# A change to a kernel

A Trainium2 kernel in raw Bass. Each change is traced through the code before it is run; then its result is given, and at the end why.

## The inputs

From the reference program:

~~~python
D_MODEL = 1024
BATCH = 1
SEQ = 128
DEPTH = 2
DEC_BATCH = 1
DEC_SEQ = 256
PAST_LEN = 128
GRID_W = 64
N_MIXERS = 2
N_CONV_LAYERS = (DEPTH + 1) // 2
N_DN_LAYERS = DEPTH // 2
D_FF = 2816
CONV_WIDTH = 31
DN_HEADS = 8
DN_DK = 128
DN_DV = 128
DN_QK = DN_HEADS * DN_DK
DN_VD = DN_HEADS * DN_DV
DN_PROJ = 2 * DN_QK + 2 * DN_VD + 4 * DN_HEADS
DN_SHORT_CONV = 3
DN_CHUNK = 64
N_MOD = 9
DEEPNORM_ALPHA = (2.0 * DEPTH) ** 0.25
DEEPNORM_BETA = (8.0 * DEPTH) ** -0.25
LN_EPS = 1e-5
kernel_name = "hybrid_conv_deltanet_flow_step"
_drawn_inputs = setup_inputs
def setup_inputs(seed: int = 0) -> dict:
    key = jax.random.key(seed)
    ks = jax.random.split(key, 32)
    f32 = jnp.float32
    nrm = lambda i, shape, s: jax.random.normal(ks[i], shape, f32) * s
    d = D_MODEL
    dt = jnp.exp(jax.random.uniform(ks[24], (N_DN_LAYERS, 2, DN_HEADS), f32, np.log(1e-3), np.log(1e-1)))
    return {
        "x_prompt": nrm(0, (BATCH, SEQ, d), 1.0),
        "x_sample": nrm(1, (DEC_BATCH, DEC_SEQ, d), 1.0),
        "state_delta": nrm(2, (DEC_BATCH, N_DN_LAYERS, 2, DN_HEADS, DN_DK, DN_DV), 0.3),
        "c": nrm(3, (DEC_BATCH, d), 1.0),
        "c_ctx": nrm(4, (d,), 1.0),
        "w_mod": nrm(5, (DEPTH, d, N_MOD * d), 0.5 * d ** -0.5),
        "b_mod": nrm(6, (DEPTH, N_MOD * d), 0.02),
        "ln_g": 1.0 + nrm(7, (DEPTH, 3, d), 0.02),
        "ln_b": nrm(8, (DEPTH, 3, d), 0.02),
        "ffn_w_in": nrm(9, (DEPTH, 2, d, 2 * D_FF), d ** -0.5),
        "ffn_w_out": nrm(10, (DEPTH, 2, D_FF, d), DEEPNORM_BETA * D_FF ** -0.5),
        "cv_w1": nrm(11, (N_CONV_LAYERS, d, 2 * d), d ** -0.5),
        "cv_b1": nrm(12, (N_CONV_LAYERS, 2 * d), 0.02),
        "cv_dw": nrm(13, (N_CONV_LAYERS, CONV_WIDTH, d), CONV_WIDTH ** -0.5),
        "cv_dwb": nrm(14, (N_CONV_LAYERS, d), 0.02),
        "cv_ln_g": 1.0 + nrm(15, (N_CONV_LAYERS, d), 0.02),
        "cv_ln_b": nrm(16, (N_CONV_LAYERS, d), 0.02),
        "cv_w2": nrm(17, (N_CONV_LAYERS, d, d), DEEPNORM_BETA * d ** -0.5),
        "cv_b2": nrm(18, (N_CONV_LAYERS, d), 0.02),
        "dn_w_in": nrm(19, (N_DN_LAYERS, d, DN_PROJ), d ** -0.5),
        "dn_conv": nrm(20, (N_DN_LAYERS, DN_SHORT_CONV, 2 * DN_QK + DN_VD), DN_SHORT_CONV ** -0.5),
        "dn_a_log": jnp.log(jax.random.uniform(ks[21], (N_DN_LAYERS, 2, DN_HEADS), f32, 1.0, 16.0)),
        "dn_dt_bias": jnp.log(jnp.expm1(dt)),
        "dn_norm_g": 1.0 + nrm(22, (N_DN_LAYERS, DN_DV), 0.02),
        "dn_w_out": nrm(23, (N_DN_LAYERS, DN_VD, d), DEEPNORM_BETA * DN_VD ** -0.5),
    }
def setup_inputs(seed=0):
    import zlib
    import numpy as np
    out = dict(_drawn_inputs(seed))
    spreads = {}
    factors = {'cv_b1': 8.0,
     'cv_dwb': 8.0,
     'cv_ln_g': 31.196,
     'cv_ln_b': 30.938,
     'cv_b2': 8.0,
     'dn_norm_g': 58.929}
    for name, (base, spread) in spreads.items():
        noise = np.random.default_rng([zlib.crc32(name.encode()), seed]).standard_normal(out[name].shape)
        drawn = base * np.exp(spread * noise) if base else spread * noise
        out[name] = __import__('jax').numpy.asarray(drawn.astype(out[name].dtype))
    for name, factor in factors.items():
        out[name] = (out[name] * factor).astype(out[name].dtype)
    return out
~~~

## The kernel

This version passes the check below. Parts that the changes do not touch are left out, as marked.

~~~python
import numpy as np
import concourse.bass as bass
from concourse import mybir
F32 = mybir.dt.float32
F32R = mybir.dt.float32r
ACT = mybir.ActivationFunctionType
ALU = mybir.AluOpType
ds = bass.ds
P = 128
D = 1024
KC = D // P
DEPTH = 2
DFF = 2816
FC = DFF // P
TP, TS = 128, 256
T = TP + TS
NT = T // P
GW = 64
TAPS = 31
# ... lines 20 to 23 left out
RING = 4
# ... lines 25 to 27 left out
FFN_THIRDS = ((0, 8), (8, 15), (15, 22))
COL_BMOD = (0, P)
COL_LNG, COL_LNB = 72, P + 72
# ... lines 31 to 34 left out
MOD_FIRST = 2
# ... lines 36 to 42 left out
BASE_LEVEL = 4
BASE = 1 << BASE_LEVEL
SYSTEMS = 2 * NT * H
def program(nc, x_prompt, x_sample, state_delta, c, c_ctx, w_mod, b_mod, ln_g, ln_b, ffn_w_in, ffn_w_out,
            cv_w1, cv_b1, cv_dw, cv_dwb, cv_ln_g, cv_ln_b, cv_w2, cv_b2,
            dn_w_in, dn_conv, dn_a_log, dn_dt_bias, dn_norm_g, dn_w_out,
            y_prompt, y_sample, new_state, stages=6):
    from contextlib import ExitStack
    ctx = ExitStack()
    with ctx:
        def sb(name, shape, dt=F32, where=ctx):
            return where.enter_context(nc.sbuf_tensor(name, shape, dt))
        def sem(name):
            return ctx.enter_context(nc.semaphore(name))
# ... lines 57 to 71 left out
        ident = sb("ident", [P, P])
        mean_w = sb("mean_w", [P, P])
        eps = sb("eps", [P, 1])
        begun = sb("begun", [P, 4])
        r_sum = sb("r_sum", [P, T])
        square = sb("square", [P, 4, T])
        k_head = sb("k_head", [P, T])
        rstd = sb("rstd", [P, T])
        with ExitStack() as region:
            mod_raw = sb("mod_raw", [P, 4, D], F32, region)
# ... lines 82 to 91 left out
        with ExitStack() as region:
            act_hi = sb("act_hi", [P, FC, T], F32R, region)
            act_lo = sb("act_lo", [P, FC, T], F32R, region)
            silu_g = sb("silu_g", [P, 2, T], F32, region)
            act_full = sb("act_full", [P, 2, T], F32, region)
        with ExitStack() as region:
            x_rows = sb("x_rows", [P, NT, D], F32, region)
# ... lines 99 to 113 left out
        with ExitStack() as region:
# ... lines 115 to 142 left out
            exp_a, tot, g_col, end_decay, g_decay, tot_decay, minus_beta_g, pre, soft, pos, log_a, beta = (
                sb(n, [P, NT, 2 * H], F32, region) for n in small_names)
            ab_rows = sb("ab_rows", [4 * H, T], F32, region)
# ... lines 146 to 151 stand in the diff
        decay = square[:, 0:2, :].rearrange("p d (t c) -> p d t c", c=P)
        q_decay = square[:, 2:4, :]
        q_head = rstd
# ... lines 155 to 161 left out
        g_sel, row_sel = (of_systems(flat4(square)[:, n * 2 * T:(n + 1) * 2 * T]) for n in range(2))
# ... lines 163 to 171 left out
        flipped_rows = [flat4(tile)[0:SYSTEMS, 0:P * BASE // 2].rearrange("m (i p) -> m i p", p=P) for tile in (square, h_full)]
# ... lines 173 to 177 left out
        bank = [ctx.enter_context(nc.psum_tensor(f"bank{n}", [P, 512], F32)) for n in range(8)]
        mean_ps, var_ps = bank[4], bank[5]
        mod_ps = [bank[6][:, half * MW:(half + 1) * MW] for half in range(2)]
        mod_turned_ps = [bank[7][:, half * 2 * P:(half + 1) * 2 * P] for half in range(2)]
# ... lines 182 to 184 left out
            return bank[(0, 1, 2)[o - (KC - 3)]]
        def u_bank(k, d):
# ... lines 187 to 193 stand in the diff
        w_in = [sem(f"w_in{n}") for n in range(RING)]
        w_hi_ready = sem("w_hi_ready")
# ... lines 196 to 202 stand in the diff
        mod_ready = sem("mod_ready")
        small = sem("small")
# ... lines 205 to 207 left out
        act_lo_ready = sem("act_lo_ready")
        r_ready = sem("r_ready")
        r_scaled = sem("r_scaled")
# ... lines 211 to 221 left out
        x_ready = sem("x_ready")
# ... lines 223 to 307 left out
        conv_normed = sem("conv_normed")
        conv_act = sem("conv_act")
        conv_hi = sem("conv_hi")
# ... lines 311 to 316 stand in the diff
        y_dst = (y_prompt[0, :, :], y_sample[0, 0:P, :], y_sample[0, P:2 * P, :])
        def norm_of(s):
            return s + (s > 0)
        PE_CHUNK = KC // 2 - 1
        PE_SEQ = range(KC - 3, KC)
        PE_TAPS = [(o, tap) for o in (PE_CHUNK, *PE_SEQ) for tap in range(TAPS)]
        V_CHUNKS = [o for o in range(KC) if o != PE_CHUNK and o not in PE_SEQ]
# ... lines 324 to 330 left out
        def v_taps_done(o):
            last = len(V_CHUNKS) if o in PE_SEQ else V_CHUNKS.index(o) + 1
# ... lines 333 to 350 left out
        chunk, half_of = MOD_FIRST, [0] * (9 * DEPTH)
        for k in range(stages):
# ... lines 353 to 361 left out
            chunk += MOD_IN_NORM.get(k, 0)
        assert chunk == 9 * DEPTH
        mod_glu = range(mod_in_chunk[1], mod_conv_chunk)
# ... lines 365 to 370 stand in the diff
            return (range(0, 2), *(range(n, n + 1) for n in range(2, KC)), range(0))[q]
        @block.sync
        def _(sp):
            def load_unit(u, slot, src, chunks=8, first=False):
                if not first:
                    sp.wait_ge(w_hi_ready, u - RING + 1)
                    sp.wait_ge(w_lo_ready, u - RING + 1)
                sp.dma_start(w_raw[:, slot, 0:chunks], src).then_inc(w_in[slot], 16)
            def load_mod(g0, i, k):
                sp.wait_ge(mod_used, KC * i + (KC * g0 + k - 3))
                src = w_mod[g0 // 9, k * P:(k + 1) * P, ds(i * D + g0 % 9 * D, D)]
                sp.dma_start(mod_raw[:, k % 4], src).then_inc(mod_in[k % 4], 16)
            def ffn_in_units(s, pair, eighth=0, beside=None, first=False, which=range(4)):
                wv = ffn_of(s)[0].rearrange("(k p) m -> p k m", p=P)
                for j in range(4):
                    col = (j % 2) * DFF + (j // 2) * P
                    if j in which:
                        load_unit(UNIT0[s] + 4 * pair + j, j, wv[:, :, ds(pair * (2 * P) + col, P)], first=first)
# ... lines 389 to 391 left out
            def load_norm_slices(groups, part):
                if part == 0:
# ... lines 394 to 396 left out
                for g in groups[1:]:
                    for k in range(4 * part, 4 * part + 4):
                        load_mod(g, 0, k)
            def load_glu_slice(m):
                load_mod(mod_glu[0], m // KC, m % KC)
            def load_early(g, slices):
# ... lines 403 to 412 stand in the diff
            load_early(1, range(6, KC))
            ffn_in_units(0, 0, first=True, which=range(2, 4))
            for s in range(stages):
                u0 = UNIT0[s]
                if is_ffn[s]:
                    if s == 0:
                        for half in range(2):
                            ffn_in_units(s, half, 4 * half, 0, which=range(4 * half))
                        with sp.Fori(1, MOD_BESIDE_IN[s]) as i:
                            for half in range(2):
                                ffn_in_units(s, 2 * i + half, 4 * half, i)
                        with sp.Fori(2 * MOD_BESIDE_IN[s], FC // 2) as i:
                            ffn_in_units(s, i)
                    else:
# ... lines 427 to 430 left out
                        ffn_in_units(s, 1, 0, 0 if s in MOD_BESIDE_IN else None, which=range(2, 4))
                        if s in MOD_BESIDE_IN:
# ... lines 433 to 438 stand in the diff
                            a, b = FFN_THIRDS[q % 3]
                            load_unit(u0 + 2 * FC + 12 * i + q, q % RING, wv[:, a:b, ds(i * (4 * P) + (q // 3) * P, P)], b - a)
                elif s == 1:
                    wv = cv_w1[0].rearrange("(k p) m -> p k m", p=P)
                    def load_first(n):
                        col = n // 4 * (2 * P) + (n % 2) * D + (n % 4 // 2) * P
# ... lines 445 to 469 left out
                elif s == 4:
# ... lines 471 to 474 left out
                    sp.wait_ge(mean_ready, s)
                    sp.dma_start(w_ab[:, :, :], dn_w_in[0, :, DN_BLOCKS * P:].rearrange("(k p) m -> p k m", p=P)).then_inc(dn_small_in, 16)
                    sp.dma_start(dt_a[:, 0, :], dn_dt_bias[0].rearrange("d h -> (d h)").partition_broadcast(P)).then_inc(dn_small_in, 16)
                    sp.dma_start(dt_a[:, 1, :], dn_a_log[0].rearrange("d h -> (d h)").partition_broadcast(P)).then_inc(dn_small_in, 16)
                    sp.dma_start(norm_g[:, :], dn_norm_g.rearrange("a p -> p a")).then_inc(dn_small_in, 16)
# ... lines 480 to 487 left out
                    for h in range(H):
                        if h:
                            sp.wait_ge(state_out, 16 * h)
                        sp.wait_ge(head_done, h + 1)
                        sp.dma_start(s_old[:, :, :], s_src[:, h]).then_inc(state_in, 16)
                        sp.wait_ge(s_stored, 2 * h + 2)
                        sp.dma_start(s_dst[:, h], s_out[:, :, :]).then_inc(state_out, 16)
                    for o in range(RING, KC):
                        load_unit(u0 + DN_BLOCKS + o, o % RING, wv[:, :, o * P:(o + 1) * P])
                    sp.wait_ge(state_out, 16 * H)
                    sp.wait_ge(head_done, H + 1)
                for g in mod_norm_chunk[s][:1]:
# ... lines 500 to 508 stand in the diff
        @block.gpsimd
        def _(pool):
            pool.memset(ident[:, :], 0.0).then_inc(consts, 1)
            pool.wait_ge(consts, 1)
            pool.memset(mean_w[:, :], 1.0 / D).then_inc(consts, 1)
            pool.wait_ge(consts, 2)
            pool.memset(eps[:, :], LN_EPS).then_inc(consts, 1)
# ... lines 516 to 528 left out
            def sum_squares(norm):
                for j, (a, b) in enumerate(ADDS):
# ... lines 531 to 534 left out
                    pool.tensor_tensor(squares_at[a], squares_at[a], squares_at[b], ALU.add).then_inc(sum_g, 1)
            def conv_on_pool():
                for o in range(PE_CHUNK):
                    out = conv[:, o, TP:T].rearrange("p (g w) -> p g w", w=GW)
                    for tap in range(1, TAPS):
# ... lines 540 to 543 left out
                        pool.tensor_tensor(out, out, row_prod[:, n % 4], ALU.add).then_inc(tap_g, 1)
# ... lines 545 to 548 left out
            def delta_on_pool():
# ... lines 550 to 576 left out
                for n in range(BASE_LEVEL, LEVELS):
                    b = 1 << n
                    for up in range(2):
                        part = masks[:, 2 * (n - BASE_LEVEL) + up].rearrange("p (a c) -> p a c", c=2 * b)[:, :, up * b:(up + 1) * b]
                        first = (1 - up) * b
# ... lines 582 to 591 left out
                with pool.Fori(0, H) as h:
                    pool.wait_ge(norm_spread, h + 1)
                    for form, m in enumerate((inv, inv_t)):
                        for d in range(2):
                            whole = [P, NT, P // BASE, BASE]
                            last = pool.tensor_tensor(m[:, d].rearrange("p t (b c) -> p t b c", c=BASE),
                                                      base_inv[:, form, d, :, ds(h, 1), :].to_broadcast(whole),
                                                      blocks[:, :].rearrange("p (b c) -> p b c", c=BASE).unsqueeze(1).to_broadcast(whole), ALU.mult)
                    last.then_inc(inv_begun, 1)
                    pool.wait_ge(inv_begun, h + 1)
                    for d in range(2):
                        for t in range(NT):
                            last = pool.tensor_tensor(v_beta[:, d, t:t + 1], v_tok[:, t, ds(h, 1)],
                                                      beta[:, t, ds(h + d * H, 1)].unsqueeze(2).to_broadcast([P, 1, P]), ALU.mult)
                    last.then_inc(v_beta_ready, 1)
# ... lines 607 to 612 left out
            for s in range(stages):
# ... lines 614 to 623 left out
                    delta_on_pool()
                pool.wait_ge(x_ready, KC * (s + 1))
                pool.wait_ge(h_ready, KC * (s + 1))
# ... lines 627 to 632 stand in the diff
                    pool.tensor_tensor(r_sum[:, :], r_sum[:, :], r[:, o], ALU.add).then_inc(r_summed, 1)
                sum_squares(norm_of(s))
        @block.scalar
        def _(act):
            def upper_w(u, slot, lap):
                if not (isinstance(u, int) and u < RING):
                    act.wait_ge(unit_used, u - RING + 1)
                act.wait_ge(w_in[slot], lap * 16)
                act.activation(w_hi[:, slot], w_raw[:, slot], ACT.Copy).then_inc(w_hi_ready, 1)
            def upper_first(o):
                act.wait_ge(h_ready, o + 1)
                act.activation(h_hi[:, o], h_full[:, o % 4], ACT.Copy).then_inc(h_hi_ready, 1)
            def upper_h(o):
                for g, a, b in GROUPS:
                    last = act.activation(h_hi[:, o, a:b], r[:, o, a:b], ACT.Identity, scale=h_scale[:, o, g:g + 1], bias=h_shift[:, o, g:g + 1])
                last.then_inc(h_hi_ready, 1)
            def squares(norm, src):
                for o in range(KC):
                    act.wait_ge(centred, KC * norm + o + 1)
                    act.activation(squares_at[o], src[:, o], ACT.Square).then_inc(squared, 1)
                act.wait_ge(var_added, norm + 1)
                act.activation(rstd[:, :], var_ps[:, 0:T], ACT.Sqrt, bias=eps[:, :]).then_inc(dev_ready, 1)
            def delta_on_scalar(u0):
# ... lines 656 to 661 left out
                act.activation(w_ab_hi[:, :, :], w_ab[:, :, :], ACT.Copy).then_inc(w_ab_ready, 1)
                def store_v(b):
                    act.wait_ge(v_turned, b + 1)
                    act.activation(v_tok[:, :, b], bank[6 + b % 2][:, 0:T].rearrange("p (t c) -> p t c", c=P),
                                   ACT.Copy).then_inc(v_stored, 1)
                for b in range(H):
# ... lines 668 to 679 left out
                    if b == 3:
# ... lines 681 to 686 left out
                        act.activation(soft[:, :, :], soft[:, :, :], ACT.Ln, bias=1.0).then_inc(gate_a, 1)
# ... lines 688 to 726 left out
                with act.Fori(0, H) as h:
# ... lines 728 to 743 left out
                    for k in range(NT):
                        for d in range(2):
# ... lines 746 to 748 left out
                            act.activation(u_sb[:, k % 2, d], u_bank(k, d)[:, 0:P], ACT.Copy).then_inc(u_copied, 1)
                        if k == 1:
                            act.wait_ge(state_in, 16 * h + 16)
                            for d in range(2):
                                act.wait_ge(s_added, 4 * h + d + 1)
                                act.activation(s_out[:, d], bank[4 + d][:, 0:P], ACT.Copy).then_inc(s_stored, 1)
                    act.wait_ge(o_added, 6 * h + 6)
                    act.activation(o_all[:, ds(h, 1)], bank[6][:, 0:T].unsqueeze(1), ACT.Copy).then_inc(head_done, 1)
                act.wait_ge(head_done, H + 1)
                for h in range(H):
                    if h >= 4:
                        act.wait_ge(o_summed, h - 3)
                    act.activation(square[:, h % 4], o_all[:, h], ACT.Square).then_inc(o_squared, 1)
                act.wait_ge(o_summed, H)
                act.activation(qk_norm[0:H, :], bank[4][0:H, 0:T], ACT.Sqrt, scale=1.0 / P, bias=eps[0:H, :]).then_inc(o_norm_ready, 1)
                for o in range(KC):
                    act.wait_ge(o_gated, H + o + 1)
                    act.activation(h_hi[:, o], h_full[:, o % 4], ACT.Copy).then_inc(o_hi, 1)
# ... lines 767 to 778 left out
            for t in TABLES:
                if t == 0:
                    act.wait_ge(consts, 4)
                for src, a, b in rows[t]:
                    act.dma_start(table[a:b, t, :], src).then_inc(table_in[t], 16)
# ... lines 784 to 790 left out
            for j in range(2, RING):
                upper_w(j, j, 1)
            for s in range(stages):
                u0 = UNIT0[s]
                if is_ffn[s]:
                    f0 = FC * ffns[s]
                    with act.Fori(0, FC // 2) as i:
                        for q in range(2):
                            act.wait_ge(unit_used, u0 + 4 * i + 2 * q + 2)
                            act.activation(silu_g[:, q], bank[2 + q][:, 0:T], ACT.Silu).then_inc(silu_ready, 1)
                            act.wait_ge(act_ready, f0 + 2 * i + q + 2)
                            act.activation(act_hi[:, ds(2 * i + q, 1)], act_full[:, ds(q, 1)], ACT.Copy).then_inc(act_hi_ready, 1)
# ... lines 803 to 810 stand in the diff
                                upper_w(u0 + 2 * FC + 12 * i + q + RING, q % RING,
                                        i * 3 + ((u0 + 2 * FC + q) // RING + 2))
                elif s == 1:
                    def row_product(o, tap):
                        n = (TAPS - 1) * o + tap - 1
                        src = glu_row[:, o, :, tap:tap + GW]
                        w = params[:, COL_DW + tap * KC + o:COL_DW + tap * KC + o + 1]
                        if tap == 0:
                            act.wait_ge(glu_ready, o + 2)
                            act.activation(conv[:, o, TP:T].rearrange("p (g w) -> p g w", w=GW), src, ACT.Identity, scale=w,
                                           bias=params[:, COL_DWB + o:COL_DWB + o + 1]).then_inc(row_tap, 1)
                        else:
                            if n > 3:
                                act.wait_ge(tap_g, n - 3)
                            act.activation(row_prod[:, n % 4], src, ACT.Copy, scale=w).then_inc(row_tap, 1)
# ... lines 826 to 831 left out
                    for o in range(KC):
                        act.wait_ge(unit_used, u0 + 2 * o + 2)
                        act.activation(sigm[:, o % 2], bank[2 + o % 2][:, 0:T], ACT.Sigmoid,
                                       bias=params[:, COL_B1 + KC + o:COL_B1 + KC + o + 1]).then_inc(sigm_ready, 1)
# ... lines 836 to 842 left out
                    def store_taps(o):
                        act.wait_ge(diag_used, taps_used(o))
                        whole = ((bank[2], 0, TP), (bank[3], TP, T)) if o == PE_CHUNK else ((seq_ps(o), 0, TP),)
                        for ps, a, b in whole:
                            act.activation(conv[:, o, a:b], ps[:, 0:b - a], ACT.Identity,
                                           bias=params[:, COL_DWB + o:COL_DWB + o + 1]).then_inc(tap_p, 1)
# ... lines 849 to 861 left out
                    for o in range(KC):
# ... lines 863 to 865 left out
                        act.activation(conv_full[:, o % 4], conv[:, o], ACT.Silu, scale=params[:, COL_CLNG + o:COL_CLNG + o + 1],
                                       bias=params[:, COL_CLNB + o:COL_CLNB + o + 1]).then_inc(conv_act, 1)
                        act.wait_ge(conv_act, o + 1)
                        act.activation(h_hi[:, o], conv_full[:, o % 4], ACT.Copy).then_inc(conv_hi, 1)
                    for o in range(KC):
# ... lines 871 to 874 left out
                        act.activation(y_biased[:, o % 2], bank[o % 2][:, 0:T], ACT.Identity,
                                       bias=params[:, COL_B2 + o:COL_B2 + o + 1]).then_inc(y_ready, 1)
# ... lines 877 to 881 left out
                for o in range(KC):
# ... lines 883 to 887 left out
                    act.activation(x[:, o], r[:, o], ACT.Identity, scale=params[:, COL_LNG + n:COL_LNG + n + 1],
                                   bias=params[:, COL_LNB + n:COL_LNB + n + 1]).then_inc(x_ready, 1)
        @block.vector
        def _(dve):
# ... lines 892 to 897 left out
            def store_mod(g0, i, half=0):
                dve.wait_ge(mod_turned, i + g0 + 1)
                pairs = lambda ap: ap.rearrange("p (j e) c -> p j e c", e=2)
                src = mod_turned_ps[half].rearrange("p (e j c) -> p j e c", e=2, j=4)[:, :, :, 0:2]
                bias = params[:, ds(KC * i + (COL_BMOD[g0 // 9] + g0 % 9 * KC), KC)].unsqueeze(2).to_broadcast([P, KC, 2])
# ... lines 903 to 924 left out
            def modulate(k, o, src, scale, shift):
                if KC * k + o >= 4:
                    dve.wait_ge(h_lo_ready, KC * k + o - 3)
                for g, a, b in GROUPS:
                    last = dve.tensor_scalar(h_full[:, o % 4, a:b], src[:, o, a:b], scale[:, o, g:g + 1],
# ... lines 930 to 946 left out
            def conv_on_vector(u0):
                copy_groups(mod_norm_chunk[0])
                dve.wait_ge(pads_ready, 2)
                taps, last = 0, {}
                def glu(o):
                    dve.wait_ge(sigm_ready, o + 1)
                    bias = params[:, COL_B1 + o:COL_B1 + o + 1]
# ... lines 954 to 1016 left out
            def delta_on_vector(u0):
# ... lines 1018 to 1168 left out
                with dve.Fori(0, H) as h:
# ... lines 1170 to 1173 left out
                    for d in range(2):
                        for t in range(NT):
                            last = dve.scalar_tensor_tensor(qk_decay[:, d, t], bank[2 + d][:, t * P:(t + 1) * P], g_col[:, t, ds(h + d * H, 1)],
# ... lines 1177 to 1191 left out
                    for n in range(BASE_LEVEL, LEVELS):
# ... lines 1193 to 1199 left out
                        if m == 0:
                            dve.wait_ge(k_turned, h + 1)
                            for d in range(2):
                                for k in range(2):
                                    t = SCAN[d][k]
                                    last = dve.tensor_scalar(k_decay[:, d, k], bank[6][:, t * P:(t + 1) * P], end_decay[:, t, ds(h + d * H, 1)],
# ... lines 1206 to 1241 left out
            for o in range(KC):
                dve.wait_ge(turned, 5 + o + 1)
                dve.tensor_copy(x[:, o], bank[o % 2][:, 0:T]).then_inc(x_ready, 1)
# ... lines 1245 to 1254 left out
            for s in range(stages):
                u0 = UNIT0[s]
                if is_ffn[s]:
                    f0 = FC * ffns[s]
                    def in_pair(pair, beside=None, taken=()):
                        for q in range(2):
# ... lines 1261 to 1264 left out
                            dve.wait_ge(silu_ready, f0 + 2 * pair + q + 1)
                            dve.tensor_tensor(act_full[:, q], silu_g[:, q], bank[q][:, 0:T], ALU.mult).then_inc(act_ready, 1)
                            dve.wait_ge(act_hi_ready, f0 + 2 * pair + q + 1)
                            dve.tensor_tensor(act_lo[:, ds(2 * pair + q, 1)], act_full[:, ds(q, 1)],
                                              act_hi[:, ds(2 * pair + q, 1)].bitcast(F32), ALU.subtract).then_inc(act_lo_ready, 1)
# ... lines 1270 to 1278 left out
                    else:
# ... lines 1280 to 1285 left out
                        with dve.Fori(1 + 2 * MOD_BESIDE_IN.get(s, 0), FC // 2) as i:
# ... lines 1287 to 1295 left out
                dve.wait_ge(r_scaled, s + 1)
                def add_gated(done, count, o, ps):
                    dve.wait_ge(done, count)
                    for g, a, b in GROUPS:
# ... lines 1300 to 1315 stand in the diff
                        if o == 3:
                            store_groups(mod_conv)
                        if o < KC - 1 and u0 + 2 * KC + o + RING < LAST_UNIT:
# ... lines 1319 to 1324 left out
                more = s + 1 < stages
# ... lines 1326 to 1334 left out
                for o in range(KC):
# ... lines 1336 to 1338 left out
                    if o < KC - 1:
                        normalise(o + 1)
                    if more:
# ... lines 1342 to 1351 stand in the diff
                pe.matmul(ps, w_hi[:, w_slot, k], a_hi, start=start, stop=False)
                pe.matmul(ps, w_hi[:, w_slot, k], a_lo, start=False, stop=False)
                return pe.matmul(ps, w_lo[:, w_slot, k], a_hi, start=False, stop=stop)
            def unit(u, slot, ps, hi, lo, chunks, first=True, last=True):
                pe.wait_ge(w_lo_ready, u + 1)
                for n, k in enumerate(chunks):
                    mm = split_product(ps, slot, n, hi[:, k], lo[:, k], first and n == 0, last and n == len(chunks) - 1)
                mm.then_inc(unit_used, 1)
# ... lines 1360 to 1393 left out
            def mod_slice(g0, i, k):
                half = half_of[g0 + i] if isinstance(i, int) else 0
                if k == 0 and not isinstance(i, int):
                    pe.wait_ge(mod_copied, i + g0)
                elif k == 0:
                    same = [g for g in range(g0 + i) if half_of[g] == half]
                    if same:
                        pe.wait_ge(mod_copied, same[-1] + 1)
                pe.wait_ge(mod_in[k % 4], i * 32 + (32 * (g0 - MOD_FIRST) + 16 * (k // 4 + 1)))
                for j in range(4):
                    mm = pe.matmul(mod_ps[half][MOD_COLS * j:MOD_COLS * (j + 1), :], cond[:, k, :], mod_raw[:, k % 4, MW * j:MW * (j + 1)],
                                   start=(k == 0), stop=(k == KC - 1))
                mm.then_inc(mod_used, 1)
# ... lines 1407 to 1413 stand in the diff
                mm.then_inc(mod_used, 1)
            def turn_mod(g0, i, stored=0):
                if not (isinstance(i, int) and g0 + i == 0):
                    pe.wait_ge(mod_ready, i + g0 - stored)
                pe.wait_ge(mod_copied, i + g0 + 1)
                half = half_of[g0 + i] if isinstance(i, int) else 0
                for e in range(2):
                    mm = pe.transpose(mod_turned_ps[half][:, e * P:(e + 1) * P], mod_rows[half][:, e * P:(e + 1) * P], ident[:, :])
# ... lines 1422 to 1425 left out
            def delta_on_tensor(u0):
# ... lines 1427 to 1448 left out
                for b in range(H):
# ... lines 1450 to 1479 left out
                    if b == 6:
                        pe.wait_ge(gate_v, 5)
                        cols = bank[5][:, 0:6 * H].rearrange("p (t c) -> p t c", t=NT)
# ... lines 1483 to 1632 left out
                for o in range(2, KC):
                    pe.wait_ge(r_ready, KC * 4 + o)
                    unit(u0 + DN_BLOCKS + o, o % RING, bank[2 + o % 2][:, 0:T], h_hi, h_lo, range(KC))
            pe.wait_ge(consts, 6)
            loads = (2, 2, 1, 2, 7)
            for n, t in enumerate(TABLES):
# ... lines 1639 to 1641 left out
                pe.transpose(bank[n % 4][:, 0:P], table[:, t, :], ident[:, :]).then_inc(turned, 1)
            pe.wait_ge(cond_ready, 2)
            for k in range(KC):
# ... lines 1645 to 1652 stand in the diff
                for t in range(NT):
                    mm = pe.transpose(bank[o % 2][:, t * P:(t + 1) * P], x_rows[:, t, o * P:(o + 1) * P], ident[:, :])
                mm.then_inc(turned, 1)
# ... lines 1656 to 1658 left out
            for s in range(stages):
                u0 = UNIT0[s]
                if is_ffn[s]:
                    f0 = FC * ffns[s]
                    def in_pair(pair, eighth=0, beside=None, taken=()):
                        for q in range(2):
# ... lines 1665 to 1674 left out
                            pe.wait_ge(act_ready, f0 + 2 * pair + q + 1)
                    if s == 0:
# ... lines 1677 to 1680 left out
                        with pe.Fori(2 * MOD_BESIDE_IN[s], FC // 2) as i:
                            in_pair(i)
                    else:
                        in_pair(0, taken=mod_norm_chunk[s - 1])
                        if s in MOD_BESIDE_IN:
                            in_pair(1, 0, 0)
                            in_pair(2, 4, 0)
                            turn_mod(mod_in_chunk[s], 0)
# ... lines 1689 to 1694 stand in the diff
                            pe.wait_ge(act_lo_ready, f0 + b)
                            unit(v0 + 12 * i + q, q % RING, bank[(q // 3) % 2][:, 0:T], act_hi, act_lo, range(a, b),
                                 first=(a == 0), last=(b == FC))
                            if q % 3 == 2:
                                pe.wait_ge(r_ready, KC * s + 4 * i + q // 3 + 1)
                elif s == 1:
                    for i in range(KC // 2):
                        for q in range(2):
                            for j, ps in ((2 * q, bank[q]), (2 * q + 1, bank[2 + q])):
# ... lines 1704 to 1706 left out
                                elif j >= 2:
                                    unit(u0 + 4 * i + j, j, ps[:, 0:T], h_hi, h_lo, range(KC))
# ... lines 1709 to 1726 left out
                    for n, (o, tap) in enumerate(PE_TAPS):
# ... lines 1728 to 1730 left out
                        first, final = tap == 0, tap == TAPS - 1
                        of_tap = diag[:, n % DIAGS]
                        if o == PE_CHUNK:
                            pe.matmul(bank[2][:, 0:TP], of_tap, glu_seq[:, o, tap:tap + TP], start=first, stop=final)
                            pe.matmul(bank[3][:, 0:TS].rearrange("p (g w) -> p g w", w=GW), of_tap, glu_row[:, o, :, tap:tap + GW],
                                      start=first, stop=final).then_inc(diag_used, 1)
                        else:
# ... lines 1738 to 1740 left out
                            pe.matmul(seq_ps(o)[:, 0:TP], of_tap, glu_seq[:, o, tap:tap + TP], start=first, stop=final).then_inc(diag_used, 1)
# ... lines 1742 to 1748 left out
                    for o in range(KC):
# ... lines 1750 to 1755 left out
                        elif o >= 2:
                            unit(u0 + 2 * KC + o, o % RING, bank[o % 2][:, 0:T], h_hi, h_lo, range(KC))
                elif s == 4:
                    delta_on_tensor(u0)
                pe.wait_ge(r_summed, KC * (s + 1))
                pe.matmul(mean_ps[:, 0:T], mean_w[:, :], r_sum[:, :], start=True, stop=False)
# ... lines 1762 to 1775 stand in the diff
_OUTS = [(1, TP, D), (1, TS, D), (1, 1, 2, H, P, P)]
def kernel(**inputs):
# ... lines 1778 to 1790 left out
~~~

## The check

Each version is built for the chip and then run in the instruction-level simulator with its race detector on. The run must end, and the outputs must be finite and agree with the reference within bounds. A version can fail by a data race, a semaphore race, a deadlock, NaN or inf, wrong values, a read of memory that it has not written, or a refusal by the build. The simulator fills memory that was never written with NaN and refuses most reads of bytes that still belong to an earlier tile.

## Change 1, to the kernel above

~~~diff
--- before.py
+++ after.py
@@ -146,6 +146,12 @@
             ab = sb("ab", [P, NT, 4 * H], F32, region)
             carrier = sb("carrier", [P, 14], F32, region)
         mod_rows = [square[:, half, 0:MW] for half in range(2)]
+        out_rows = x[:, :, :].rearrange("p o t -> p (o t)").rearrange("p (t c) -> p t c", c=D)
+        STATS = ((0, 512), (512, 896), (896, D))
+        stats = square[:, 0, 0:18 * NT].rearrange("p (t n c) -> p t n c", t=NT, c=6)
+        moments = square[:, 1, 0:2 * NT].rearrange("p (t c) -> p t c", c=2)
+        row_rstd, row_mean = square[:, 2, 0:NT], square[:, 3, 0:NT]
+        last_g, last_b = mod_raw[:, 0], mod_raw[:, 1]
         lin = step_p[:, :, :, :].rearrange("p d t c -> p d (t c)")
         v_silu = v_beta[:, :, :, :].rearrange("p d t c -> p d (t c)")
         z = r
@@ -187,7 +193,7 @@
             return bank[2 + d] if k != 1 else bank[d]
         consts = sem("consts")
         table_in = [sem(f"table_in{n}") for n in range(5)]
-        x_in = [sem(f"x_in{n}") for n in range(NT)]
+        x_in = sem("x_in")
         turned = sem("turned")
         table_out = sem("table_out")
         cond_ready = sem("cond_ready")
@@ -196,7 +202,7 @@
         w_lo_ready = sem("w_lo_ready")
         unit_used = sem("unit_used")
         mod_in = [sem(f"mod_in{n}") for n in range(4)]
-        mod_early_in = [sem(f"mod_early_in{n}") for n in range(MOD_FIRST * KC)]
+        mod_early_in = [sem(f"mod_early_in{n}") for n in range(KC // 2 + KC)]
         mod_used = sem("mod_used")
         mod_copied = sem("mod_copied")
         mod_turned = sem("mod_turned")
@@ -311,6 +317,12 @@
         conv_lo = sem("conv_lo")
         y_ready = sem("y_ready")
         rows_ready = sem("rows_ready")
+        row_turned = sem("row_turned")
+        row_stored = sem("row_stored")
+        row_stats = sem("row_stats")
+        row_dev = sem("row_dev")
+        row_centred = sem("row_centred")
+        last_gb_in = sem("last_gb_in")
         out_done = sem("out_done")
         block = ctx.enter_context(nc.Block())
         x_src = (x_prompt[0, :, :], x_sample[0, 0:P, :], x_sample[0, P:2 * P, :])
@@ -365,6 +377,8 @@
         mod_conv = range(mod_conv_chunk, mod_conv_chunk + MOD_IN_CONV_NORM)
         BEFORE_NORM = 4
         TABLES = (3, 4, 0, 1, 2)
+        def early_in(n):
+            return mod_early_in[n // 2 if n < KC else n - KC // 2]
         def early_raw(n):
             return mod_raw[:, n] if n < 4 else mod_early[:, n - 4]
         def in_slices(q):
@@ -403,10 +417,10 @@
                 for k in slices:
                     n = KC * g + k
                     src = w_mod[0, k * P:(k + 1) * P, g * D:(g + 1) * D]
-                    sp.dma_start(early_raw(n), src).then_inc(mod_early_in[n], 16)
+                    sp.dma_start(early_raw(n), src).then_inc(early_in(n), 16)
             load_early(0, range(KC))
             for t in range(NT):
-                sp.dma_start(x_rows[:, t, :], x_src[t]).then_inc(x_in[t], 16)
+                sp.dma_start(x_rows[:, t, :], x_src[t]).then_inc(x_in, 16)
             ffn_in_units(0, 0, first=True, which=range(0, 1))
             load_early(1, range(0, 6))
             ffn_in_units(0, 0, first=True, which=range(1, 2))
@@ -433,6 +447,10 @@
                             ffn_in_units(s, 2, 4, 0)
                         with sp.Fori(2 + (s in MOD_BESIDE_IN), FC // 2) as i:
                             ffn_in_units(s, i)
+                    if s == stages - 1:
+                        sp.wait_ge(mod_used, KC * 9 * DEPTH)
+                        for row, src in ((last_g, ln_g), (last_b, ln_b)):
+                            sp.dma_start(row, src[s // 3, s % 3].partition_broadcast(P)).then_inc(last_gb_in, 16)
                     wv = ffn_of(s)[1].rearrange("(k p) m -> p k m", p=P)
                     with sp.Fori(0, 2) as i:
                         for q in range(12):
@@ -500,9 +518,9 @@
                     for k in range(BEFORE_NORM):
                         load_mod(g, 0, k)
             for n in range(2 * NT):
-                half, t = n // NT, n % NT
+                t, half = n // 2, n % 2
                 sp.wait_ge(rows_ready, n + 1)
-                sp.dma_start(y_dst[t][:, 512 * half:512 * half + 512], x_rows[:, t, 512 * half:512 * half + 512]).then_inc(out_done, 16)
+                sp.dma_start(y_dst[t][:, 512 * half:512 * half + 512], out_rows[:, t, 512 * half:512 * half + 512]).then_inc(out_done, 16)
             sp.wait_ge(out_done, 2 * 16 * NT)
             if stages > 4:
                 sp.wait_ge(state_out, 16 * H)
@@ -627,6 +645,8 @@
                 pool.tensor_scalar(r[:, :, :], x[:, :, :], ALPHA, 0.0, ALU.mult, ALU.add).then_inc(r_scaled, 1)
                 if s == 1:
                     conv_on_pool()
+                if s == stages - 1:
+                    continue
                 for o in range(KC - 1):
                     pool.wait_ge(r_ready, KC * s + o + 2)
                     pool.wait_ge(r_summed, KC * s + o + 1)
@@ -803,8 +823,21 @@
                             for j in range(2):
                                 upper_w(u0 + 4 * i + 2 * q + j + RING, 2 * q + j, i + (u0 // RING + 2))
                     if s == stages - 1:
-                        for q in range(3 * KC - RING):
-                            upper_w(u0 + 2 * FC + q + RING, q % RING, (u0 + 2 * FC + q) // RING + 2)
+                        def store_rows(o):
+                            act.wait_ge(row_turned, o + 1)
+                            act.activation(out_rows[:, :, o * P:(o + 1) * P], bank[4 + o % 2][:, 0:T].rearrange("p (t c) -> p t c", c=P),
+                                           ACT.Copy).then_inc(row_stored, 1)
+                        act.wait_ge(r_scaled, stages)
+                        for q in range(3 * KC):
+                            if q < 3 * KC - RING:
+                                upper_w(u0 + 2 * FC + q + RING, q % RING, (u0 + 2 * FC + q) // RING + 2)
+                            if q >= 4 and q % 3 == 1:
+                                store_rows(q // 3 - 1)
+                        act.activation(begun[:, 3:4], eps[:, :], ACT.Sqrt)
+                        store_rows(KC - 1)
+                        act.wait_ge(row_stats, 4 * NT)
+                        act.activation(row_rstd, moments[:, :, 1], ACT.Sqrt, bias=eps[:, :]).then_inc(row_dev, 1)
+                        continue
                     else:
                         with act.Fori(0, 2) as i:
                             for q in range(12):
@@ -1300,16 +1333,56 @@
                         last = dve.scalar_tensor_tensor(r[:, ds(o, 1), a:b], ps[:, a:b].unsqueeze(1), gate[:, ds(o, 1), g:g + 1],
                                                         r[:, ds(o, 1), a:b], ALU.mult, ALU.add)
                     last.then_inc(r_ready, 1)
+                def row_moments(n, stored):
+                    dve.wait_ge(row_stored, stored)
+                    a, b = STATS[n]
+                    for t in range(NT):
+                        dve.bn_stats(stats[:, t, n, :], out_rows[:, t, a:b]).then_inc(row_stats, 1)
+                def last_norm():
+                    row_moments(2, KC)
+                    dve.wait_ge(row_stats, 3 * NT)
+                    for t in range(NT):
+                        dve.bn_aggr(moments[:, t, :], stats[:, t, :, :]).then_inc(row_stats, 1)
+                    dve.wait_ge(row_stats, 4 * NT)
+                    dve.tensor_scalar(row_mean, moments[:, :, 0], -1.0, None, ALU.mult).then_inc(row_stats, 1)
+                    dve.wait_ge(row_stats, 4 * NT + 1)
+                    dve.wait_ge(last_gb_in, 32)
+                    def piece(n):
+                        t, half = n // 2, n % 2
+                        return t, out_rows[:, t, 512 * half:512 * half + 512], slice(512 * half, 512 * half + 512)
+                    def centre(n):
+                        t, part, cols = piece(n)
+                        dve.scalar_tensor_tensor(part, part, row_mean[:, t:t + 1], last_g[:, cols], ALU.add, ALU.mult).then_inc(row_centred, 1)
+                    def finish(n):
+                        t, part, cols = piece(n)
+                        dve.wait_ge(row_centred, n + 1)
+                        dve.scalar_tensor_tensor(part, part, row_rstd[:, t:t + 1], last_b[:, cols], ALU.mult, ALU.add).then_inc(rows_ready, 1)
+                    centre(0)
+                    dve.wait_ge(row_dev, 1)
+                    dve.reciprocal(row_rstd, row_rstd).then_inc(row_stats, 1)
+                    centre(1)
+                    dve.wait_ge(row_stats, 4 * NT + 2)
+                    for n in range(2 * NT):
+                        finish(n)
+                        if n + 2 < 2 * NT:
+                            centre(n + 2)
                 if is_ffn[s]:
                     v0 = u0 + 2 * FC
                     def out_body(i, units):
                         for q in range(12):
+                            if s == stages - 1 and 12 * i + q == 3 * 4 + 2:
+                                row_moments(0, 4)
+                            if s == stages - 1 and 12 * i + q == 3 * 7 + 2:
+                                row_moments(1, 7)
                             if q % 3 == 2:
                                 add_gated(unit_used, v0 + 12 * i + q + 1, 4 * i + q // 3, bank[(q // 3) % 2])
                             if q < units:
                                 lower_w(v0 + 12 * i + q + RING, q % RING)
                     out_body(0, 12)
                     out_body(1, 12 - RING if s == stages - 1 else 11)
+                    if s == stages - 1:
+                        last_norm()
+                        continue
                 elif s == 1:
                     for o in range(KC):
                         add_gated(y_ready, o + 1, o, y_biased[:, o % 2])
@@ -1342,10 +1415,6 @@
                         dve.wait_ge(h_ready, KC * (s + 1) + o + 1)
                         dve.wait_ge(h_hi_ready, KC * (s + 1) + o + 1)
                         dve.tensor_tensor(h_lo[:, o], h_full[:, o % 4], h_hi[:, o].bitcast(F32), ALU.subtract).then_inc(h_lo_ready, 1)
-            for n in range(2 * NT):
-                half, t = n // NT, n % NT
-                dve.wait_ge(turned, 5 + KC + n + 1)
-                dve.tensor_copy(x_rows[:, t, 512 * half:512 * half + 512], bank[n % 4][:, :]).then_inc(rows_ready, 1)
         @block.tensor
         def _(pe):
             def split_product(ps, w_slot, k, a_hi, a_lo, start, stop):
@@ -1407,7 +1476,7 @@
             def early_slice(g, k):
                 if g and k == 0:
                     pe.wait_ge(mod_copied, g)
-                pe.wait_ge(mod_early_in[KC * g + k], 16)
+                pe.wait_ge(early_in(KC * g + k), 16 if g else 32)
                 for j in range(4):
                     mm = pe.matmul(mod_ps[0][MOD_COLS * j:MOD_COLS * (j + 1), :], cond[:, k, :],
                                    early_raw(KC * g + k)[:, MW * j:MW * (j + 1)], start=(k == 0), stop=(k == KC - 1))
@@ -1645,8 +1714,7 @@
                 early_slice(0, k)
             pe.wait_ge(table_out, 5)
             turn_mod(0, 0)
-            for t in range(NT):
-                pe.wait_ge(x_in[t], 16)
+            pe.wait_ge(x_in, 16 * NT)
             for o in range(KC):
                 if o >= 2:
                     pe.wait_ge(x_ready, o - 1)
@@ -1689,6 +1757,24 @@
                         with pe.Fori(1 + 2 * MOD_BESIDE_IN.get(s, 0), FC // 2) as i:
                             in_pair(i)
                     v0 = u0 + 2 * FC
+                    if s == stages - 1:
+                        def turn_rows(o):
+                            pe.wait_ge(r_ready, KC * s + o + 2)
+                            if o >= 2:
+                                pe.wait_ge(row_stored, o - 1)
+                            for t in range(NT):
+                                mm = pe.transpose(bank[4 + o % 2][:, t * P:(t + 1) * P], r[:, o, t * P:(t + 1) * P], ident[:, :])
+                            mm.then_inc(row_turned, 1)
+                        for q in range(3 * KC):
+                            a, b = FFN_THIRDS[q % 3]
+                            pe.wait_ge(act_lo_ready, f0 + b)
+                            unit(v0 + q, q % RING, bank[(q // 3) % 2][:, 0:T], act_hi, act_lo, range(a, b), first=(a == 0), last=(b == FC))
+                            if q >= 3 and q % 3 == 0:
+                                turn_rows(q // 3 - 1)
+                            if q % 3 == 2:
+                                pe.wait_ge(r_ready, KC * s + q // 3 + 1)
+                        turn_rows(KC - 1)
+                        continue
                     with pe.Fori(0, 2) as i:
                         for q in range(12):
                             a, b = FFN_THIRDS[q % 3]
@@ -1762,14 +1848,6 @@
                 pe.wait_ge(r_ready, KC * (s + 1) + 1)
                 pe.matmul(mean_ps[:, 0:T], mean_w[:, :], r[:, KC - 1], start=False, stop=True).then_inc(mean_ready, 1)
                 variance(norm_of(s), mod_norm_chunk[s])
-            for n in range(2 * NT):
-                half, t = n // NT, n % NT
-                pe.wait_ge(x_ready, KC * stages + 4 * half + 4)
-                if n >= 4:
-                    pe.wait_ge(rows_ready, n - 3)
-                for o in range(4):
-                    mm = pe.transpose(bank[n % 4][:, o * P:(o + 1) * P], x[:, 4 * half + o, t * P:(t + 1) * P], ident[:, :])
-                mm.then_inc(turned, 1)
 _INS = ['x_prompt', 'x_sample', 'state_delta', 'c', 'c_ctx', 'w_mod', 'b_mod', 'ln_g', 'ln_b', 'ffn_w_in', 'ffn_w_out',
         'cv_w1', 'cv_b1', 'cv_dw', 'cv_dwb', 'cv_ln_g', 'cv_ln_b', 'cv_w2', 'cv_b2',
         'dn_w_in', 'dn_conv', 'dn_a_log', 'dn_dt_bias', 'dn_norm_g', 'dn_w_out']
~~~

### Trace

1. The diff in order.
   - New views: `out_rows` over `x`; `stats`, `moments`, `row_rstd`, `row_mean` over `square`; `last_g`, `last_b` over `mod_raw[:, 0]` and `mod_raw[:, 1]`.
   - `x_in` becomes one semaphore, and `mod_early_in` shrinks from 16 to 12 behind `early_in`. Six semaphores are added.
   - sync: shared increments, the loads of ln_g and ln_b at the last stage, and output DMAs from `out_rows`, piece n being t = n//2, half = n%2.
   - gpsimd: the last stage skips its sums.
   - scalar: `store_rows`, a Sqrt warm-up, and the row deviation.
   - vector: `row_moments` and `last_norm`; the final copies go.
   - tensor: the last output projection is unrolled with `turn_rows` (banks 4, 5); the final mean, variance and transposes go.

2. Does `early_in` separate the slices? For n = 0..7, n//2 gives 0..3; for n = 8..15, n-4 gives 4..11. That makes 12 names, equal to KC//2 + KC. Group 0 waits for 32, the total of its two DMAs, so no partial sum of two DMAs can meet it, which is the hazard the Trainium skill's DMA page describes for a shared semaphore. Group 1 waits for 16 with one DMA each. `x_in` is awaited once, at 48, its full total. Semaphore count: 2 + 4 removed, 6 added, so no growth.

3. Can the ln rows land on live `mod_raw` data? The load waits for `mod_used` at 8*9*2 = 144. Early slices give 16; `load_mod` counts in the same scale (`KC * g0 + k - 3`), and 16 further chunks give 128, total 144. So every slice has been read by its matmuls. Stage 5 needs its own modulation before its output is gated, so its last slices are loaded earlier on this queue and the wait can end. `mod_raw` sits in a region whose end is not printed. In stage 0 modulation loads run beside the in-projection that fills `act_hi`, whose chunks must survive to the output projection, so the two do not share bytes. The vector engine waits for 32 on `last_gb_in`, the total.

4. Can `out_rows` overwrite a live `x`? 8*384 = 3072 = 3*1024, so the view fits. Pool reads x for `r_scaled`, after x_ready 48 and h_ready 48; the scalar engine waits for `r_scaled` 6. Pool's single instruction is complete by then, and modulation reading x precedes h_ready. The former transposes of x are removed. It closes.

5. Does `turn_rows(o)` read a finished r? `r_ready` has an offset of one: the old mean waited KC*(s+1)+1 for the last chunk. So KC*5+o+2 is chunk o: 42 for o=0, 49 for o=7. `add_gated` increments after the last group. The waits at q%3 == 2 stay at KC*5+q//3+1, which is the previous chunk, freeing the bank that the next chunk writes.

6. Are banks 4 and 5 free? They held `mean_ps` and `var_ps` of stage 4. The scalar read of `var_ps` raises `dev_ready` before normalisation, and the first turn waits for stage 5's vector work. Afterwards o=2 waits row_stored 1, o=7 waits row_stored 6, which is the store of the same bank two turns earlier. The open accumulation is in bank 0 or 1, so the transposes cannot clear its written-bits.

7. Can the three queues block each other? Middle trip: vector q=14 waits row_stored 4, that is, store 3 at scalar q=13. That step first raises unit v0+17, needing unit_used of unit 13; unit 13 needs its low half from vector q=9. Store 3 needs turn 3 at tensor q=12, which needs chunk 3 from vector q=11. All precede vector q=14.
   Late trip: vector q=23 waits 7 stores; store 6 is at scalar q=22, with no upper_w there since 22 >= 20; turn 6 is at tensor q=21, needing chunk 6 from vector q=20. Units 22 and 23 have their low halves from vector q=18 and q=19. The last store needs turn 7, which needs chunk 7 from q=23. First trip: scalar q=4 stores 0 after tensor q=3 turned it, needing chunk 0 from vector q=2. No cycle.

8. Do the statistics read written bytes? Pieces 0:512, 512:896 and 896:1024 are chunks 0-3, 4-6 and 7, with 4, 7 and 8 stores awaited. Counts run 3, 6, 9; bn_aggr waits 9 and gives 12; the mean waits 12 and gives 13; centring waits 13. The scalar Sqrt waits 12 and sets `row_dev`; the reciprocal waits on that and gives 14, awaited before the first `finish`. All `row_stats` increments come from one queue. The pieces have unequal lengths, and the Trainium skill does not say how bn_aggr weighs them; the six-value records and two outputs are the only printed shape evidence.

9. Is `square` free? Stats lie in [0], moments in [1], both also `mod_rows`. Modulation rows are read by transposes that raise `mod_turned`, which `store_mod` awaits on the vector queue, and stage 5's gates must be stored before gating. Rows 2 and 3 were last squares of stage 4's norm, consumed before `var_added`, which the scalar awaits. No overlap follows.

10. Is the arithmetic right? Transposes turn r[feature, token] into rows, token t*P+p at column o*P. Then (row - mean)*g, then *rstd + b, with rstd = 1/sqrt(var+eps): the same norm. ln index 5//3 = 1, 5%3 = 2. Is the in-place update ordered? `finish(n)` waits row_centred n+1; after finish(0) comes centre(2), third increment; finish(5) waits 6, given by centre(5) after finish(3). The output DMA n waits rows_ready n+1 and uses the same t and half.

11. Do removed waits strand anyone? The `continue`s and the removed final transposes drop the waits: those for stage 5's r_summed, mean, squares and x_ready. `rows_ready` still totals 6 and `out_done` 96. The warm-up writes `begun[:, 3:4]` on scalar alone in the printed lines, from `eps`, long since written.

12. Operands: bn_stats takes at most 512 elements; scalars are [P, 1] fp32 at partition 0; no Pool operand is in PSUM; two-input vector instructions start both inputs at partition 0, so no cross-quadrant hazard arises. `tensor_scalar` with None as second scalar rests on its unseen signature.

13. Weighing: no printed line yields a fault. The riskiest access is the scalar store into `x` through `out_rows`, closed by `act.wait_ge(r_scaled, stages)`. The remaining doubt is in the merging of unequal pieces and unprinted aliasing of `mod_raw`. The forecast is a pass.

Verdict before the run: it passes the check (chance of passing: 83 in 100).

### Result

The version passed the check.

## Why change 1 passed

A near version deadlocked:

~~~text
DeadlockException: Deadlock detected!
simulate(): machine quiescent with 17 timeline(s) still parked — deadlock:
  core 0 I-12338: parked on SemWait { wait: SyncWait { sync_type: semaphore, id: 142, ant_name: Some("r_ready"), wait_mode: sem_ge_imm, wait_value: Some(46), wait_reg: None }, receive_overhead_ns: 12 }
  core 0 I-12564: parked on SemWait { wait: SyncWait { sync_type: semaphore, id: 96, ant_name: Some("barrier_Pool_Activation_PE_DVE_SP_gather"), wait_mode: sem_ge_imm, wait_value: Some(4), wait_reg: None }, receive_overhead_ns: 8 }
[cut]
~~~

From that version to this one:

~~~diff
--- before.py
+++ after.py
@@ -1371,6 +1371,8 @@
                     def out_body(i, units):
                         for q in range(12):
-                            if s == stages - 1 and 12 * i + q in (3 * 4 + 2, 3 * 7 + 2):
-                                row_moments(i, 4 + 3 * i)
+                            if s == stages - 1 and 12 * i + q == 3 * 4 + 2:
+                                row_moments(0, 4)
+                            if s == stages - 1 and 12 * i + q == 3 * 7 + 2:
+                                row_moments(1, 7)
                             if q % 3 == 2:
                                 add_gated(unit_used, v0 + 12 * i + q + 1, 4 * i + q // 3, bank[(q // 3) % 2])
~~~

The easiest place to break is the vector queue pausing for row stores inside the loop that produces the chunks those stores need. `if s == stages - 1 and 12 * i + q == 3 * 4 + 2:` followed by `row_moments(0, 4)` keeps it right. At index 14 the vector engine has finished chunks 0 to 3, and four stores need exactly those. At index 23 it has finished chunks 0 to 6, and `row_moments(1, 7)` needs seven.

The near version wrote `row_moments(i, 4 + 3 * i)`. Both 14 and 23 fall in the trip with i = 1, so index 14 asked for seven stores while only four could exist. `add_gated` for chunk 4 stands below that wait, so `r_ready` stays at 45 (40 plus the offset of one plus four chunks). `turn_rows(4)`, at tensor q = 15, waits for `KC * s + o + 2` = 46, the value in the message. The message does not name the engine, but that wait is the likely parked one, with unit 15's low half already raised at vector index 11. The scalar queue then lacks turn 4, so stores stop at four.

The deciding rule comes from the code: a queue executes its waits in order, and this wait needs a later instruction of the same queue.

The trace in hindsight. The forecast was right. Step 7 decided it: it paired index 14 with store 3 and index 23 with store 6, and its numbers recount correctly.

Step 3 inferred from interleaved loads that `mod_raw` and `act_hi` are apart, with the region's end left out. Step 9 rested on `squares_at`, also left out, and step 12's limit of 512 elements for bn_stats was a guess. The pass settles, for the checker, the aliasing doubt, the merging of unequal pieces and the `None` operand; a run on a chip is not run.

To carry over. When a wait on another engine's progress is put inside an unrolled loop that feeds that engine, compute the awaited count at each firing index, with the loop variable's actual value, and compare it with what the queue has already produced.
